# A change to a kernel

A Trainium2 kernel in Tile. Each change is traced through the code before it is run; then its result is given, and at the end why.

## The inputs

From the reference program:

~~~python
D_MODEL = 1024
BATCH = 1
SEQ = 512
DEPTH = 2
CHUNK = 64
Q_BLOCK = 128
ROPE_THETA = 10000.0
NORM_EPS = 1e-6
F32 = jnp.float32
SSM_HEAD_DIM = 64
SSM_HEADS = D_MODEL // SSM_HEAD_DIM
SSM_INNER = SSM_HEADS * SSM_HEAD_DIM
SSM_STATE = 128
SSM_GROUPS = 2
CONV_WIDTH = 4
SSM_CONV_CH = SSM_INNER + 2 * SSM_GROUPS * SSM_STATE
DIFF_HEAD_DIM = 64
DIFF_HEADS = D_MODEL // (2 * DIFF_HEAD_DIM)
DIFF_WIDTH = DIFF_HEADS * 2 * DIFF_HEAD_DIM
EVEN_SIZES = (SSM_INNER, SSM_CONV_CH, SSM_HEADS, DIFF_WIDTH, DIFF_WIDTH, DIFF_WIDTH)
EVEN_IN = SSM_INNER + SSM_CONV_CH + SSM_HEADS + 3 * DIFF_WIDTH
EVEN_MIX = SSM_INNER + DIFF_WIDTH
S5_WIDTH = D_MODEL // 2
S5_GROUP = 16
S5_GROUPS = S5_WIDTH // S5_GROUP
S5_STATE = 64
MLA_HEADS = 8
MLA_NOPE = 64
MLA_ROPE = 32
MLA_V = 64
MLA_Q_RANK = 384
MLA_KV_RANK = 256
MLA_WIDTH = MLA_HEADS * MLA_V
ODD_SIZES = (S5_WIDTH, MLA_Q_RANK, MLA_KV_RANK, MLA_ROPE)
ODD_IN = S5_WIDTH + MLA_Q_RANK + MLA_KV_RANK + MLA_ROPE
~~~

The reference program's inputs, by name, type and shape:

~~~text
x: float32 [1, 512, 1024]
positions: int32 [1, 512]
norm_mix: float32 [2, 1024]
ev_w_in: float32 [1, 1024, 5648]
ev_conv_w: float32 [1, 4, 1536]
ev_conv_b: float32 [1, 1536]
ev_dt_bias: float32 [1, 16]
ev_a_log: float32 [1, 16]
ev_d_skip: float32 [1, 16]
ev_gate_norm: float32 [1, 1024]
ev_lambdas: float32 [1, 4, 64]
ev_subln: float32 [1, 128]
ev_w_out: float32 [1, 2048, 1024]
od_w_in: float32 [1, 1024, 1184]
od_lam_re: float32 [1, 32, 64]
od_lam_im: float32 [1, 32, 64]
od_log_step: float32 [1, 32]
od_b_re: float32 [1, 32, 64, 16]
od_b_im: float32 [1, 32, 64, 16]
od_c_re: float32 [1, 32, 16, 64]
od_c_im: float32 [1, 32, 16, 64]
od_d_skip: float32 [1, 512]
od_w_glu: float32 [1, 512, 512]
od_b_glu: float32 [1, 512]
od_q_norm: float32 [1, 384]
od_w_uq: float32 [1, 384, 768]
od_kv_norm: float32 [1, 256]
od_w_ukv: float32 [1, 256, 1024]
od_w_out: float32 [1, 1024, 1024]
norm_ffn: float32 [2, 1024]
ffn_gate: float32 [2, 1024, 2816]
ffn_up: float32 [2, 1024, 2816]
ffn_down: float32 [2, 2816, 1024]
norm_final: float32 [1024]
~~~

## The kernel

This version passes the check below. Parts that the changes do not touch are left out, as marked.

~~~python
import math
from contextlib import ExitStack
import numpy as np
import concourse.bass as bass
import concourse.tile as tile
from concourse import mybir
from concourse._compat import with_exitstack
F32 = mybir.dt.float32
F32R = mybir.dt.float32r
BF16 = mybir.dt.bfloat16
I32 = mybir.dt.int32
AF = mybir.ActivationFunctionType
# ... lines 13 to 15 left out
P = 128
T = 512
# ... lines 18 to 24 left out
NEG = -1.0e30
# ... lines 26 to 42 left out
    for _ in range(n):
# ... lines 44 to 49 left out
def _chunks():
    c = {}
    def cols(c0, n=P):
        return np.arange(c0, c0 + n)
    def row(flat, name, mat, c0, ncol, k0=0, nk=8, per=2):
        us = [(mat, k0, nk, cols(c0 + j, min(P, ncol - j))) for j in range(0, ncol, P)]
        for j in range(0, len(us), per):
            c[f"{name}{j}"] = (flat, us[j:j + per])
    row("w0", "dt", "ev_w_in", 2560, 16)
    row("w0", "bc", "ev_w_in", 2048, 512, per=1)
    row("w0", "x", "ev_w_in", 1024, 1024)
    row("w0", "z", "ev_w_in", 0, 1024)
    for h in range(8):
        c[f"qk{h}"] = ("w0", [("ev_w_in", 0, 8, cols(o + P * h)) for o in (2576, 3600)])
# ... lines 64 to 68 left out
    for l in range(2):
        j0 = 0
        for p, nj in enumerate(PARTS):
            for j in range(j0, j0 + nj):
                c[f"g{l}_{j}"] = (f"f{l}", [(f"{n}{l}", 0, 8, cols(P * j)) for n in ("ffn_gate", "ffn_up")])
            row(f"f{l}", f"d{l}_{p}_", f"ffn_down{l}", 0, D, j0, nj)
# ... lines 75 to 79 left out
    def heads(per, h0, nh, c0, n):
        return np.concatenate([cols(per * h + c0, n) for h in range(h0, h0 + nh)])
# ... lines 82 to 92 left out
CHUNKS = _chunks()
CH, WLEN = {}, {}
for _k, (_f, _p) in CHUNKS.items():
    _n = [nk * len(cc) for _, _, nk, cc in _p]
    CH[_k] = (_f, WLEN.get(_f, 0), _n)
    WLEN[_f] = WLEN.get(_f, 0) + P * sum(_n)
def _bc(ap, shape, axis):
    return ap.unsqueeze(axis).broadcast_to(shape)
class Trunk:
    def __init__(self, ctx, tc, a, out):
        self.ctx, self.tc, self.nc, self.a, self.out = ctx, tc, tc.nc, a, out
        self.n = 0
    def nm(self, s):
        self.n += 1
        return f"{s}_{self.n}"
    def pool(self, ctx, name, bufs=1, space=None):
        kw = {} if space is None else {"space": space}
        return ctx.enter_context(self.tc.tile_pool(name=name, bufs=bufs, **kw))
    def t(self, pool, shape, tag, dt=F32, bufs=None):
        kw = {} if bufs is None else {"bufs": bufs}
        return pool.tile(shape, dt, tag=tag, name=self.nm(tag), **kw)
# ... lines 114 to 119 left out
    def ps(self, tag):
        return self.t(self.pp[tag], [P, T], tag)
    def sm_tile(self):
        return self.ps("tp")
    def wload(self, key):
        flat, off, n = CH[key]
        raw = self.t(self.wraw, [P, 2048], "raw")
        self.nc.sync.dma_start(out=raw[:, :sum(n)],
                               in_=self.a[flat][off:off + P * sum(n)].rearrange("(p n) -> p n", p=P))
        return raw
    def wsplit(self, raw, o, nk, cw, keep=None):
        nc = self.nc
        n = nk * cw
        if keep is None:
            hi, lo = (self.t(self.whl, [P, 1024], x, F32R) for x in ("whi", "wlo"))
        else:
            hi, lo = (self.t(self.finp, [P, n], f"{x}{keep}", F32R) for x in ("kh", "kl"))
        nc.scalar.copy(out=hi[:, :n], in_=raw[:, o:o + n])
        nc.vector.tensor_tensor(out=lo[:, :n], in0=raw[:, o:o + n], in1=hi[:, :n].bitcast(F32), op=ALU.subtract)
        return [x[:, :n].rearrange("p (k c) -> p k c", k=nk) for x in (hi, lo)]
    def mm3(self, ps, hi, lo, k0, xs, m, start=True, stop=True):
        nc = self.nc
        n = len(xs)
        for j, (xh, xl) in enumerate(xs):
# ... lines 144 to 147 left out
    def unit(self, key, sub, xs, evac, tags=("mm",), body=None, keep=None):
        _, _, nk, cc = CHUNKS[key][1][sub]
        return {"key": key, "sub": sub, "nk": nk, "m": len(cc), "xs": xs, "evac": evac, "tags": tags, "body": body,
                "keep": keep}
# ... lines 152 to 154 left out
    def prep(self, u):
        if "w" in u:
            return
        if u["keep"] in self.kept:
            u["w"] = self.kept[u["keep"]]
            return
# ... lines 161 to 169 stand in the diff
        else:
            tag = u["tags"][self.n_unit % len(u["tags"])]
            self.n_unit += 1
            ps = self.ps(tag)
            hi, lo = u["w"]
            self.mm3(ps[:u["m"], :], hi, lo, 0, u["xs"](), u["m"])
            if self.held is None:
# ... lines 177 to 188 left out
    def later(self, n, *fs):
        for j, f in enumerate(fs):
            self.queue.append([n * (j + 1), f])
    def flush(self):
        while self.queue:
            x = min(self.queue, key=lambda y: y[0])
            self.queue.remove(x)
            x[1]()
    def release(self):
        held, self.held = self.held, None
        for evac, ps in held:
            evac(ps)
# ... lines 201 to 211 stand in the diff
        self.flush()
    @staticmethod
    def weave(us, fs):
        out, k = [], 0
        for n, u in enumerate(us):
            out.append(u)
            while k < len(fs) and k * len(us) < (n + 1) * len(fs):
# ... lines 219 to 221 left out
    def stat_add(self, st, src, pool=None, tag="sacc"):
        nc = self.nc
        if st["acc"] is None:
            st["acc"] = self.t(pool or self.stp, [P, T], tag)
            nc.scalar.activation(out=st["acc"], in_=src, func=AF.Square)
        else:
# ... lines 228 to 233 stand in the diff
        nc = self.nc
        t = self.t(self.stp, [P, w], tag + "t", I32)
        nc.vector.tensor_scalar(out=t, in0=ms.bitcast(I32), scalar1=1, scalar2=None, op0=ALU.logical_shift_right)
        y = self.t(self.stp, [P, w], tag + "y", I32)
        nc.vector.tensor_scalar(out=y, in0=t, scalar1=-1.0, scalar2=float(0x5f3759df), op0=ALU.mult, op1=ALU.add)
# ... lines 239 to 242 left out
        V = nc.vector
        V.tensor_tensor(out=u, in0=cur, in1=cur, op=ALU.mult)
        V.tensor_tensor(out=u, in0=u, in1=ms, op=ALU.mult)
        V.tensor_scalar(out=v, in0=u, scalar1=0.375, scalar2=-1.25, op0=ALU.mult, op1=ALU.add)
        V.tensor_tensor(out=v, in0=v, in1=u, op=ALU.mult)
        V.scalar_tensor_tensor(out=r, in0=v, scalar=1.875, in1=cur, op0=ALU.add, op1=ALU.mult)
        V.tensor_tensor(out=u, in0=r, in1=r, op=ALU.mult)
        V.scalar_tensor_tensor(out=u, in0=u, scalar=-0.5, in1=ms, op0=ALU.mult, op1=ALU.mult)
        V.scalar_tensor_tensor(out=r, in0=u, scalar=1.5, in1=r, op0=ALU.add, op1=ALU.mult)
        return r
    def rstd_tm(self, acc, n, tag="rs", pre=None, scale=1.0):
        nc = self.nc
        ps = self.sm_tile()
# ... lines 256 to 259 left out
        if pre is None:
# ... lines 261 to 268 left out
    def rstd_row(self, rtm, dst=None):
        nc = self.nc
        ps = self.sm_tile()
# ... lines 272 to 274 left out
        if dst is None:
            return ps
        nc.scalar.copy(out=dst, in_=ps)
        return dst
    def split_x(self, pool, tag, src, g, tags=None):
        nc = self.nc
        th, tl = tags or (tag + "h", tag + "l")
        hi = self.t(pool, [P, T], th, F32R)
        lo = self.t(pool, [P, T], tl, F32R)
        if g is None:
            nc.scalar.copy(out=hi, in_=src)
            nc.vector.tensor_tensor(out=lo, in0=src, in1=hi.bitcast(F32), op=ALU.subtract)
        else:
            nc.scalar.activation(out=hi, in_=src, func=AF.Identity, scale=g)
            nc.vector.scalar_tensor_tensor(out=lo, in0=src, scalar=g, in1=hi.bitcast(F32), op0=ALU.mult,
# ... lines 290 to 294 left out
    def norm_done(self, E, also=None):
        if self.held is None:
# ... lines 297 to 299 left out
        def two():
            E["rbc"] = self.t(self.stp, [P, T], "rbc")
            self.rstd_row(E["rtm"], E["rbc"])
            self.release()
            if also is not None:
                also()
        self.later(1, one, two)
    def setup(self):
        nc, ctx = self.nc, self.ctx
        cp = self.cp = self.pool(ctx, "const")
        self.stp = self.pool(ctx, "stp")
        pad = self.pool(ctx, "pad")
        self.hp = self.pool(ctx, "hp")
        self.xnp = self.pool(ctx, "xnp")
        self.tmp = self.pool(ctx, "tmp")
        self.wraw = self.pool(ctx, "wraw", 2)
        self.whl = self.pool(ctx, "whl", 2)
# ... lines 317 to 323 stand in the diff
        nc.scalar.dma_start(out=self.par_sb, in_=self.a["par"])
        nc.scalar.dma_start(out=self.cst_sb, in_=self.a["cst"])
        self.ident = self.cst("ident")
        self.ones = self.t(cp, [P, P], "ones")
        nc.gpsimd.memset(self.ones, 1.0)
        self.mrow = self.t(cp, [1, P], "mrow", BF16)
        nc.gpsimd.memset(self.mrow[:, 0:64], 1.0)
        nc.gpsimd.memset(self.mrow[:, 64:128], 0.0)
        self.nrow = self.t(cp, [1, 64], "nrow", BF16)
        nc.gpsimd.memset(self.nrow, NEG)
        self.rowb = self.t(cp, [P, 32], "rowb")
        nc.scalar.dma_start(out=self.rowb, in_=self.a["rowp"].broadcast_to([P, 32]))
        self.sel = self.t(cp, [64, 16], "sel", F32R)
        nc.scalar.copy(out=self.sel, in_=self.cst("sel")[0:64, :])
        self.halfpi = self.t(cp, [P, 1], "hpi")
        nc.gpsimd.memset(self.halfpi, math.pi / 2)
        self.h = [self.t(self.hp, [P, T], f"h{i}") for i in range(KD)]
        self.xn = [None] * KD
    def load_x(self):
        nc = self.nc
        for i in range(KD):
            nc.sync.dma_start(out=self.h[i], in_=self.a["xt"][i * P:(i + 1) * P, :])
            if i == 3:
                self.raws["bc0"] = self.wload("bc0")
# ... lines 348 to 359 left out
    def run(gen):
        for _ in gen:
            pass
    def turns(self, f, ang, tmp, w=T, pool=False):
        v = self.nc.vector
        e = self.nc.gpsimd if pool else v
        hi, lo, g, r = tmp
# ... lines 367 to 369 left out
        for n, (src, c) in enumerate(((hf, INV2PI[0]), (lo, INV2PI[0]), (hf, INV2PI[1]))):
            yield
            v.tensor_scalar(out=g, in0=src, scalar1=c, scalar2=None, op0=ALU.mult)
# ... lines 373 to 378 left out
        yield
# ... lines 380 to 388 left out
    def rope_tables(self, cos, sin, invf, sg, tmp, pool=False):
        nc = self.nc
        posi = tmp[0].bitcast(I32)
        self.tc.keep_in_program_order(nc.scalar.dma_start(out=posi, in_=self.a["positions"].broadcast_to([P, T])))
# ... lines 393 to 395 left out
        yield from self.turns(cos, ang, tmp[2:5] + [tmp[0]], T, pool)
        yield
# ... lines 398 to 403 left out
    def even(self, E):
        nc, a = self.nc, self.a
        V, A, G, PE = nc.vector, nc.scalar, nc.gpsimd, nc.tensor
        ident = self.ident
        xs8 = lambda: self.xn
        ctx = ExitStack()
        sp = ssp = None
        def t2(tag, dt=F32, bufs=None):
            return self.t(sp, [P, T], tag, dt, bufs)
        def sm(tag, w=64, dt=F32, bufs=None):
            return self.t(ssp, [P, w], "s_" + tag, dt, bufs)
        def start():
            nonlocal sp, ssp
            sp, ssp = self.pool(ctx, "ev"), self.pool(ctx, "evs")
            self.load_x()
            self.held = []
        def first_norm():
# ... lines 421 to 425 left out
            self.rope = {n: self.t(self.cp, [P, T], "rope_" + n) for n in ("cos", "sin")}
            tq = [t2("qa0", F32R if i == 2 else F32, 2) for i in range(2)]
            tq += [t2("qa1", F32R if i == 0 else F32, 2) for i in range(2)] + [t2("k2", bufs=2)]
            E["rope"] = self.rope_tables(self.rope["cos"], self.rope["sin"], self.cst("if64"), self.cst("sg64"), tq, True)
        def rope_step():
            next(E["rope"], None)
# ... lines 432 to 552 left out
            ps = self.ps("po")
# ... lines 554 to 562 left out
            ps = self.ps("sc")
# ... lines 564 to 579 left out
        def pair_out(i, eb, ms):
            g = i // 4
            py, po = self.ps("po"), self.ps("po")
# ... lines 583 to 622 left out
        W = {}
        ov = [None] * 8
        def v_part(p, half):
            def f_(hi, lo):
                for n in range(2):
                    ps = self.ps("mm" if p or half else "sc")
                    if half == 0:
                        vt[2 * p + n] = t2(f"md{2 + n}") if p % 2 else t2("vt", bufs=2)
                    v = vt[2 * p + n]
                    for b in (2 * n, 2 * n + 1):
                        cs, bs = slice((b % 2) * 256, (b % 2) * 256 + 256), slice(b * P, (b + 1) * P)
                        for k in range(4):
                            xh, xl = self.xn[4 * half + k]
                            PE.matmul(ps[:, cs], lhsT=xh[:, bs], rhs=hi[:, k, :], start=k == 0, stop=False)
                            PE.matmul(ps[:, cs], lhsT=xl[:, bs], rhs=hi[:, k, :], start=False, stop=False)
                            PE.matmul(ps[:, cs], lhsT=xh[:, bs], rhs=lo[:, k, :], start=False, stop=k == 3)
                    for b in (2 * n, 2 * n + 1):
                        cs, r = slice((b % 2) * 256, (b % 2) * 256 + 256), E["rtm"][:, b:b + 1]
                        if half == 0:
                            A.activation(out=v[:, cs], in_=ps[:, cs], func=AF.Identity, scale=r)
                        else:
                            V.scalar_tensor_tensor(out=v[:, cs], in0=ps[:, cs], scalar=r, in1=v[:, cs],
                                                   op0=ALU.mult, op1=ALU.add)
# ... lines 646 to 658 left out
        def ev_q(hd):
            def f_(ps):
                r = rope(ps, 0.125)
                qa = [t2(f"qa{c}", F32R, 2) for c in range(2)]
                for c in range(2):
                    A.copy(out=qa[c][R[c], :], in_=r[R[c], :])
                    V.tensor_tensor(out=qa[c][R[1 - c], :], in0=r[R[c], :], in1=qa[c][R[c], :].bitcast(F32),
                                    op=ALU.subtract)
                qs[hd] = qa
            return f_
        def ev_k(hd):
            def f_(ps):
                r = rope(ps, 1.0)
                k1 = [t2(f"k1{c}", F32R, 2) for c in range(2)]
                k2 = t2("k2", F32R, 2)
                for c in range(2):
                    A.copy(out=k1[c][R[c], :], in_=r[R[c], :])
                    A.copy(out=k1[c][R[1 - c], :], in_=r[R[c], :])
                    V.tensor_tensor(out=k2[R[c], :], in0=r[R[c], :], in1=k1[c][R[c], :].bitcast(F32),
                                    op=ALU.subtract)
                ks[hd] = (k1, k2)
            return f_
        def scores(hd, qb):
# ... lines 682 to 688 left out
            pp = W["pp", hd, qb] = [t2(((("md1", "xs7"), ("hs12", "pp1")) if hd > 2 else (("md1", "fx0"), ("fx1", "pp1")))[c][qb % 2])
                                    for c in range(2)]
            for c in range(2):
                ps = self.ps("sc")
# ... lines 693 to 698 left out
            rr = sm("rr", 1, bufs=2)
# ... lines 700 to 704 left out
        def flip(hd, qb):
            n = (qb + 1) * P
            pp = W["pp", hd, qb]
# ... lines 708 to 712 left out
        def attend(hd, qb):
            if qb == 3:
                W["po", hd] = self.ps("po")
                W["sq", hd] = sm("sq", 4, bufs=2)
            po, s2, pt = W["po", hd], W["sq", hd], W["pt", hd, qb]
# ... lines 718 to 759 left out
        L = lambda f, *x: (lambda: f(*x))
        mt = ("mm", "sc")
        ux = self.units("x", 8, xs8, ev_xbc)
        items = [start] + self.units("dt", 1, xs8, ev_dt, tags=mt) + [first_norm]
        items += self.units("bc", 4, xs8, ev_xbc, 1, tags=mt, j0=8)
        rs = rope_step
# ... lines 766 to 778 left out
        def stage(n):
            def f_():
                if 0 <= n - 2 < 32:
                    flip(*steps[n - 2])
                if 0 <= n - 3 < 32:
                    attend(*steps[n - 3])
                if n >= 8 and n % 4 == 0:
                    attend_end(n // 4 - 2)
                if n < 32:
                    scores(*steps[n])
# ... lines 789 to 806 left out
    def ffn(self, l, E, gain, back=None):
        nc, a = self.nc, self.a
        V, A, G = nc.vector, nc.scalar, nc.gpsimd
        ctx = ExitStack()
# ... lines 811 to 826 left out
        items, j0 = [], 0
        for pi, nj in enumerate(PARTS):
# ... lines 829 to 841 left out
            if last and gain == "nfin":
                def du(i, hfs):
                    return self.unit(f"d{l}_{pi}_{i - i % 2}", i % 2, None, None, body=self.last_down(i, hfs, F),
                                     keep=i or None)
# ... lines 846 to 857 left out
    def last_down(self, i, hfs, F):
        nc = self.nc
        n = 256 * len(hfs)
        def f_(hi, lo):
            ps = self.ps("mm")
            cs = slice(256 * hfs[0], 256 * hfs[0] + n)
            self.mm3(ps[:, 0:n], hi, lo, 0, [(x[:, cs], y[:, cs]) for x, y in F["hid"]], P)
            h = self.h[i][:, cs]
            nc.vector.tensor_tensor(out=h, in0=h, in1=ps[:, 0:n], op=ALU.add)
            for hf in hfs:
                self.last_norm(i, hf)
# ... lines 869 to 892 left out
        ps = self.ps('sc')
# ... lines 894 to 910 left out
        V = self.nc.vector
# ... lines 912 to 915 left out
        V.tensor_scalar(out=y, in0=x, scalar1=-87.3, scalar2=88.3, op0=ALU.max, op1=ALU.min)
        V.tensor_scalar(out=n, in0=y, scalar1=1.0 / math.log(2.0), scalar2=MAGIC, op0=ALU.mult, op1=ALU.add)
        V.tensor_scalar(out=n, in0=n, scalar1=MAGIC, scalar2=None, op0=ALU.subtract)
        V.scalar_tensor_tensor(out=r, in0=n, scalar=-0.693359375, in1=y, op0=ALU.mult, op1=ALU.add)
        V.scalar_tensor_tensor(out=r, in0=n, scalar=2.12194440e-4, in1=r, op0=ALU.mult, op1=ALU.add)
        V.tensor_scalar(out=y, in0=r, scalar1=1.0 / 5040, scalar2=1.0 / 720, op0=ALU.mult, op1=ALU.add)
# ... lines 922 to 924 left out
        V.tensor_scalar(out=n, in0=n, scalar1=127.0, scalar2=None, op0=ALU.add)
        V.tensor_copy(out=i, in_=n)
        V.tensor_scalar(out=i, in0=i, scalar1=23, scalar2=None, op0=ALU.logical_shift_left)
        V.tensor_tensor(out=y, in0=y, in1=i.bitcast(F32), op=ALU.mult)
        return y
    def s5_prep(self, sp, tp):
        nc = self.nc
        V, A, G, PE = nc.vector, nc.scalar, nc.gpsimd, nc.tensor
        S = self.s5 = {}
        nc.gpsimd.memset(self.t(tp, [P, PAD5], "pad5")[:, 0:1], 0.0)
        raw = self.t(tp, [P, 4, 16, 16], "bcraw")
# ... lines 936 to 943 left out
        V.tensor_tensor(out=xr, in0=lre, in1=dl, op=ALU.mult)
        V.tensor_tensor(out=th, in0=lim, in1=dl, op=ALU.mult)
# ... lines 946 to 950 left out
        V.tensor_scalar(out=f4, in0=f, scalar1=4.0, scalar2=None, op0=ALU.mult)
        self.wrap(f4, sm("t3"))
        f4h, f4l = sm("f4h", F32R), sm("f4l")
        V.tensor_copy(out=f4h, in_=f4)
        V.tensor_tensor(out=f4l, in0=f4, in1=f4h.bitcast(F32), op=ALU.subtract)
# ... lines 956 to 961 left out
        V.tensor_tensor(out=pw[:, 0, 1, :], in0=r1, in1=cs, op=ALU.mult)
        V.tensor_tensor(out=pw[:, 1, 1, :], in0=r1, in1=sn, op=ALU.mult)
# ... lines 964 to 974 left out
        r4 = S["r4"] = self.t(self.stp, [P, 16], "s5r4")
        V.tensor_tensor(out=r4, in0=r1, in1=r1, op=ALU.mult)
        V.tensor_tensor(out=r4, in0=r4, in1=r4, op=ALU.mult)
        yield
        am, li, den, co = sm("am"), sm("li"), sm("den"), self.t(tp, [P, 2, 4, 16], "p_co")
        V.tensor_scalar(out=am, in0=pw[:, 0, 1, :], scalar1=-1.0, scalar2=None, op0=ALU.add)
        V.tensor_tensor(out=den, in0=lre, in1=lre, op=ALU.mult)
        V.tensor_tensor(out=li, in0=lim, in1=lim, op=ALU.mult)
        V.tensor_tensor(out=den, in0=den, in1=li, op=ALU.add)
        V.reciprocal(out=den, in_=den)
        V.tensor_scalar(out=li, in0=lim, scalar1=-1.0, scalar2=None, op0=ALU.mult)
        c0r, c0i = sm("c0r"), sm("c0i")
        cmul(c0r, c0i, am, pw[:, 1, 1, :], lre, li)
        V.tensor_tensor(out=co[:, 0, 3, :], in0=c0r, in1=den, op=ALU.mult)
        V.tensor_tensor(out=co[:, 1, 3, :], in0=c0i, in1=den, op=ALU.mult)
# ... lines 990 to 992 left out
        yield
        S["b"] = [[None] * 4 for _ in range(2)]
        S["cx"] = [[None] * 4 for _ in range(2)]
        S["tt"], S["rc"], S["rs"] = [None] * 4, [None] * 4, [None] * 4
        tmps = [self.t(tp, [P, 4, 16], f"p_x{n}") for n in range(2)]
        def expand(dst, cre, cim, n, src, neg):
            for j in range(n):
                for ri in range(2):
                    x, y = src[ri], src[1 - ri]
                    V.tensor_tensor(out=tmps[0], in0=src[0], in1=_bc((cre if ri == 0 else cim)(j), [P, 4, 16], 2),
                                    op=ALU.mult)
                    V.tensor_tensor(out=tmps[1], in0=src[1], in1=_bc((cim if ri == 0 else cre)(j), [P, 4, 16], 2),
                                    op=ALU.mult)
                    for g in range(2):
                        rows = slice(64 * g, 64 * g + 64)
                        o = dst[ri][rows, :, j, 16 * g:16 * g + 16]
                        if ri == 0:
                            V.tensor_tensor(out=o, in0=tmps[0][rows], in1=tmps[1][rows], op=ALU.subtract)
                        elif neg:
# ... lines 1012 to 1015 left out
        for Q in range(4):
            q0 = 4 * Q
            e = [self.t(tp, [P, 4, 4, 32], f"p_e{ri}") for ri in range(2)]
            cx = [self.t(sp, [P, 4, 5, 32], f"cx{ri}{Q}") for ri in range(2)]
# ... lines 1020 to 1023 left out
            yield
            expand(cx, lambda j: pw[:, 0, j, q0:q0 + 4], lambda j: pw[:, 1, j, q0:q0 + 4], 5,
                   [raw[:, 2, q0:q0 + 4, :], raw[:, 3, q0:q0 + 4, :]], True)
            yield
            for ri in range(2):
                ps = self.sm_tile()
                for q in range(4):
                    PE.transpose(ps[:, q * P:(q + 1) * P], e[ri][:, q].rearrange("p i c -> p (i c)"), self.ident)
                S["b"][ri][Q] = self.t(sp, [P, T], f"b{ri}{Q}")
                A.copy(out=S["b"][ri][Q], in_=ps)
                S["cx"][ri][Q] = cx[ri]
            pk = self.sm_tile()
            for ri in range(2):
                for q in range(4):
                    PE.matmul(pk[32 * q:32 * q + 32, 0:P], lhsT=e[ri][:, q, 3, :],
                              rhs=cx[ri][:, q, 0:4, :].rearrange("p j c -> p (j c)"), start=ri == 0, stop=ri == 1)
            tt = S["tt"][Q] = self.t(sp, [P, 4, P], f"tt{Q}")
            G.memset(tt, 0.0)
            for i in range(4):
                for q in range(4):
                    A.copy(out=tt[32 * i:32 * i + 32, q, 32 * i:P], in_=pk[32 * q:32 * q + 32, 0:P - 32 * i])
            yield
            c_, s_ = self.t(sp, [P, 4, P], f"rc{Q}"), self.t(sp, [P, 4, P], f"rs{Q}")
            ci = _bc(cidx, [P, 4, P], 1)
            V.tensor_tensor(out=s_, in0=_bc(f4h.bitcast(F32)[:, q0:q0 + 4], [P, 4, P], 2), in1=ci, op=ALU.mult)
            V.tensor_scalar(out=c_, in0=s_, scalar1=MAGIC, scalar2=MAGIC, op0=ALU.add, op1=ALU.subtract)
            V.tensor_tensor(out=s_, in0=s_, in1=c_, op=ALU.subtract)
            V.tensor_tensor(out=c_, in0=_bc(f4l[:, q0:q0 + 4], [P, 4, P], 2), in1=ci, op=ALU.mult)
            V.tensor_tensor(out=c_, in0=c_, in1=s_, op=ALU.add)
            self.wrap(c_, s_)
            yield
            rt = self.t(tp, [P, 4, P], "p_rt")
            A.activation(out=s_, in_=c_, func=AF.Sin, scale=2.0 * math.pi)
            A.activation(out=rt, in_=c_, func=AF.Abs)
            A.activation(out=c_, in_=rt, func=AF.Sin, bias=self.halfpi, scale=-2.0 * math.pi)
            S["rc"][Q], S["rs"][Q] = c_, s_
            yield
        self.rope = {n: self.t(self.cp, [P, T], "rope_" + n) for n in ("cos", "sin")}
        b4 = raw.rearrange("p a q h -> p (a q h)")
        tq = [x.rearrange("p a b c -> p (a b c)") for x in e]
        tq += [self.t(tp, [P, 4, P], "p_rt", F32R).rearrange("p a b -> p (a b)"), b4[:, 0:T], b4[:, T:2 * T]]
        yield from self.rope_tables(self.rope["cos"], self.rope["sin"], self.cst("if32"), self.cst("sg32"), tq)
    def odd(self, E):
        nc, a = self.nc, self.a
        V, A, G, PE = nc.vector, nc.scalar, nc.gpsimd, nc.tensor
        ident = self.ident
        xs8 = lambda: self.xn
        ctx = ExitStack()
        sp = None
# ... lines 1073 to 1078 stand in the diff
        def t5(tag, dt=F32):
            return self.t(E["s5p"], [P, T], tag, dt)
        u4, yf = [None] * 4, [None] * 4
        def ev_u(Q, ps):
            us = t2("us", bufs=2)
# ... lines 1084 to 1098 stand in the diff
                              rhs=u4[Q][:, q, :], start=True, stop=True)
            c_, s_ = (S[n][Q].rearrange("p q c -> p (q c)") for n in ("rc", "rs"))
            t = [t2(x, F32R if Q == 1 else F32) if Q < 3 else t5(x)
                 for x in (("t0", "t1", "t2", "t3"), ("cq1h", "cq1l", "cq2h", "cq2l"), ("t0", "t1", "t2", "t3"),
                           ("rc0", "rs0", "rc1", "rs1"))[Q]]
            if Q == 1:
                t = [x.bitcast(F32) for x in t]
            V.tensor_tensor(out=t[0], in0=pb[0], in1=c_, op=ALU.mult)
            V.tensor_tensor(out=t[1], in0=pb[1], in1=s_, op=ALU.mult)
            V.tensor_tensor(out=t[2], in0=pb[1], in1=c_, op=ALU.mult)
# ... lines 1109 to 1120 stand in the diff
                hr, hi = t2("hr", shape=[P, 4, P]), t2("hi", shape=[P, 4, P])
            G.memset(hr[:, :, 0:1], 0.0)
            G.memset(hi[:, :, 0:1], 0.0)
            V.tensor_tensor(out=hr[:, :, 1:P], in0=v4(t[0]), in1=v4(c_), op=ALU.mult)
            G.tensor_tensor(out=v4(t[1]), in0=v4(t[2]), in1=v4(s_), op=ALU.mult)
            V.tensor_tensor(out=hi[:, :, 1:P], in0=v4(t[2]), in1=v4(c_), op=ALU.mult)
# ... lines 1127 to 1135 stand in the diff
                PE.matmul(o, lhsT=S["tt"][Q][:, q, :], rhs=u4[Q][:, q, :], start=True, stop=False)
                PE.matmul(o, lhsT=S["cx"][0][Q][:, q, 1:5, :].rearrange("p j c -> p (j c)"), rhs=hr[:, q, :],
                          start=False, stop=False)
                PE.matmul(o, lhsT=S["cx"][1][Q][:, q, 1:5, :].rearrange("p j c -> p (j c)"), rhs=hi[:, q, :],
                          start=False, stop=True)
            yy = t2("us", bufs=2)
            for q in range(4):
                sl = slice(q * P, (q + 1) * P)
                V.scalar_tensor_tensor(out=yy[:, sl], in0=u4[Q][:, q, :], scalar=self.par("d4", 4 * Q + q),
# ... lines 1145 to 1154 stand in the diff
            def f_(j, ps):
                lst[j] = self.split_x(sp, f"{tag}{j}", ps, self.par(gain, j))
                if tag == "cq":
                    self.stat_add(st_, ps, sp, "scq")
                else:
                    self.stat_add(st_, ps)
            return f_
        def rot(raw, n, dst):
            sw = t2("hi")
            V.stream_shuffle(out=sw[0:n], in_=raw[0:n], mask=[(k + 16) % 32 for k in range(32)])
            G.tensor_tensor(out=dst, in0=raw[0:n], in1=self.rope["cos"][0:n], op=ALU.mult)
            V.tensor_tensor(out=sw[0:n], in0=sw[0:n], in1=self.rope["sin"][0:n], op=ALU.mult)
            G.tensor_tensor(out=dst, in0=dst, in1=sw[0:n], op=ALU.add)
        def ev_kr(_, ps):
            x = t2("us", bufs=2)[0:32, :]
            V.tensor_tensor(out=x, in0=ps[0:32, :], in1=E["rbc"][0:32, :], op=ALU.mult)
            E["krot"] = t5("cx10")[0:32, :]
            rot(x, 32, E["krot"])
        def rows_k():
            E["rk"] = self.rstd_tm(sk_["acc"], 256, "rk", E["rtm"])
        def rows_k2():
            E["rkb"] = self.rstd_row(E["rk"], self.t(self.stp, [P, T], "sacc"))
        def rows_q():
            E["rq"] = self.rstd_tm(sq_["acc"], 384, "rq", E["rtm"], 96.0 ** -0.5)
        def rows_q2():
            E["rqb"] = self.rstd_row(E["rq"], t2("scq"))
        vt = [None] * 4
        def values(hi, lo):
            for b in range(4):
                ps = self.ps("sc")
                bs = slice(b * P, (b + 1) * P)
                for k in range(2):
                    PE.matmul(ps, lhsT=ck[k][0][:, bs], rhs=hi[:, k, :], start=k == 0, stop=False)
                    PE.matmul(ps, lhsT=ck[k][1][:, bs], rhs=hi[:, k, :], start=False, stop=False)
                    PE.matmul(ps, lhsT=ck[k][0][:, bs], rhs=lo[:, k, :], start=False, stop=k == 1)
                vt[b] = t5(f"b0{b}")
                A.activation(out=vt[b], in_=ps, func=AF.Identity, scale=E["rk"][:, b:b + 1])
        qr, qk = [None, None], [None] * 4
        def ev_qr(half):
            def f_(ps):
                x = t2("us", bufs=2)
                V.tensor_tensor(out=x, in0=ps, in1=E["rqb"], op=ALU.mult)
                qr[half] = t5(f"tt{2 + half}")
                rot(x, P, qr[half])
            return f_
        def ev_qk(m, n):
# ... lines 1201 to 1207 stand in the diff
                    h4 = (2 * m + hh) % 4
                    src = qr[m // 2][32 * h4:32 * h4 + 32, :] if n == 0 else E["krot"]
                    A.copy(out=x[hh][64:96, :], in_=src)
            return f_
        yd = [None] * 4
        W = {}
        def scores(m, qb):
            n = (qb + 1) * P
            nm, ss, rr = (self.t(self.stp, [P, 2], x, bufs=2) for x in ("nmx", "ssum", "rsum"))
# ... lines 1217 to 1232 stand in the diff
            pt = W["pt", m, qb] = [t5(f"tt{hh}") if qb % 2 else t2(f"u4{hh}") for hh in range(2)]
            for hh in range(2):
                tp = self.sm_tile()
                for kb in range(qb + 1):
                    PE.transpose(tp[:, kb * P:(kb + 1) * P], pp[hh][:, kb * P:(kb + 1) * P], ident)
                (A.copy if hh else V.tensor_copy)(out=pt[hh][:, :n], in_=tp[:, :n])
        def attend(m, qb):
            if qb == 3:
                W["po", m] = self.ps("po")
            po, pt = W["po", m], W["pt", m, qb]
            for kb in range(qb + 1):
                for hh in range(2):
                    h = 2 * m + hh
                    PE.matmul(po[64 * hh:64 * hh + 64, qb * P:(qb + 1) * P], lhsT=vt[kb][:, 64 * h:64 * h + 64],
                              rhs=pt[hh][:, kb * P:(kb + 1) * P], start=kb == 0, stop=kb == qb)
            if qb:
                return
            hi, lo = (t5(f"cx{n}{3 - m}", F32R) for n in range(2))
            A.copy(out=hi, in_=po)
            V.tensor_tensor(out=lo, in0=po, in1=hi.bitcast(F32), op=ALU.subtract)
            yd[m] = (hi, lo)
        yh, yc = [None] * 4, [None] * 4
        def y_split(Q):
            yh[Q] = self.split_x(self.xnp, f"x{Q}", yf[Q], None)
        def ev_glu(j, ps):
            sg = t2("us", bufs=2)
            A.activation(out=sg, in_=ps, func=AF.Sigmoid, bias=self.par("bglu", j))
            V.tensor_tensor(out=sg, in0=sg, in1=yf[j], op=ALU.mult)
            hi, lo = t2(f"t{j}", F32R), t2(("hr", "hi", "u42", "u43")[j], F32R)
            perm = sg.rearrange("p (i c) -> p c i", i=4)
            hv, lv = (x.rearrange("p (c i) -> p c i", i=4) for x in (hi, lo))
            A.copy(out=hv, in_=perm)
# ... lines 1265 to 1272 left out
        L = lambda f, *x: (lambda *y: f(*x, *y))
        mt = ("mm", "sc")
        uu = self.units("u", 4, xs8, ev_u, tags=mt)
        uck = self.units("ck", 2, xs8, ev_c(ck, "ck", sk_, "kn"))
        ec = ev_c(cq, "cq", sq_, "qn")
        ucq = self.units("cq", 2, xs8, ec) + [self.unit("cr", 0, xs8, L(ec, 2))]
        ukr = [self.unit("cr", 1, xs8, L(ev_kr, 0))]
        lq, lk = lambda: cq, lambda: ck
        def uqr(half):
            return self.unit(("vq", "qn0")[half], (1, 4)[half], lq, ev_qr(half))
# ... lines 1283 to 1292 stand in the diff
                if 0 <= n - 2 < 16:
                    flip(*steps[n - 2])
                if 0 <= n - 3 < 16:
                    attend(*steps[n - 3])
                if n < 16:
                    scores(*steps[n])
            return f_
        ug = self.units("gl", 4, lambda: yh, ev_glu, 4)
        uc = self.units("yc", 8, lambda: yc, ev_oc, 4)
        at = [stage(n) for n in range(19)]
        items += [L(y_split, Q) for Q in range(4)] + ug + at[:4]
        items += self.weave(uqk(2), at[4:8])
        items += self.weave(uc[:3] + uqk(3), at[8:12])
        items += self.weave(uc[3:], at[12:])
        items += self.units("yd", 8, lambda: yd, ev_od, 4)
        items += [self.flush, ctx.close]
        return items
@with_exitstack
def tile_trunk(ctx, tc, a, out):
    k = Trunk(ctx, tc, a, out)
# ... lines 1313 to 1315 left out
    def open_s5():
        E2["s5p"] = k.pool(c2, "s5")
        E2["prep"] = k.s5_prep(E2["s5p"], k.pool(c3, "s5t"))
        E1["st"] = E0["st2"]
    def back():
        next(E2["prep"], None)
    def close_s5t():
        for _ in E2["prep"]:
# ... lines 1324 to 1331 left out
    items = k.even(E0) + [open_s5] + k.ffn(0, E1, "nm1", back) + [close_s5t]
# ... lines 1333 to 1336 left out
def _cols(v):
    return np.ascontiguousarray(np.asarray(v).reshape(-1, P).T)
def pack(i):
    i = {k: np.asarray(v) for k, v in i.items()}
    f = np.float32
    par = np.zeros((P, NPAR), f)
    def put(n, v):
        o, w = PAR[n]
        par[:v.shape[0], o:o + w] = v
# ... lines 1346 to 1353 left out
    put("dsk", _cols(np.repeat(i["ev_d_skip"][0], 64)))
    put("sub", _cols(i["ev_subln"][0]))
    put("lam", i["ev_lambdas"][0].T)
# ... lines 1357 to 1361 left out
    put("lst", _cols(np.repeat(i["od_log_step"][0], 64)))
    put("d4", np.tile(i["od_d_skip"][0].reshape(16, 32).T, (4, 1)))
    cst = np.zeros((P, NCST), f)
# ... lines 1365 to 1367 left out
    r = np.arange(P)
    putc("ident", np.eye(P))
    mask = (r[:, None] <= r[None, :]).astype(f)
    cidx = np.ascontiguousarray(np.broadcast_to(r[None, :], (P, P))).astype(f)
    if64 = (10000.0 ** (-np.arange(32) * (2.0 / 64))).astype(f)
    if32 = (10000.0 ** (-np.arange(16) * (2.0 / 32))).astype(f)
    putc("if64", if64[r % 32][:, None])
    putc("if32", if32[r % 16][:, None])
# ... lines 1376 to 1387 stand in the diff
    flat = {}
    for f_, parts in CHUNKS.values():
        flat.setdefault(f_, []).append(np.concatenate(
            [mats[n][k0 * P:(k0 + nk) * P, cc].reshape(nk, P, -1).transpose(1, 0, 2).reshape(P, -1)
             for n, k0, nk, cc in parts], axis=1).ravel())
    for f_, v in flat.items():
        arrays[f_] = np.concatenate(v)
    return {k: np.ascontiguousarray(v) for k, v in arrays.items()}
def _t16(v):
    return v.reshape(16, P, 16).transpose(1, 0, 2).reshape(P, 256)
def kernel(**inputs):
# ... lines 1399 to 1404 left out
    for n, v in arrays.items():
        feed[f"in_{n}_dram"] = v
        aps[n] = nc.dram_tensor(f"in_{n}_dram", v.shape, mybir.dt.from_np(v.dtype), kind="ExternalInput").ap()
    out = nc.dram_tensor("out_0_dram", (T, D), F32, kind="ExternalOutput").ap()
# ... lines 1409 to 1411 left out
    return r.results[0]["out_0_dram"].reshape(1, T, D)
~~~

## The check

Each version is built for the chip and then run in the instruction-level simulator with its race detector on. The run must end, and the outputs must be finite and agree with the reference within bounds. A version can fail by a data race, a semaphore race, a deadlock, NaN or inf, wrong values, a read of memory that it has not written, or a refusal by the build. The simulator fills memory that was never written with NaN and refuses most reads of bytes that still belong to an earlier tile. Tile gives a tile its slot at its first write; tiles of one tag take their slots in the order in which the code first writes them, while other ready work may be reordered; a deadlock over slots is found when the kernel is built.

## Change 1, to the kernel above

~~~diff
--- before.py
+++ after.py
@@ -161,9 +161,16 @@
         if u["key"] not in self.raws:
             self.raws[u["key"]] = self.wload(u["key"])
         o = sum(CH[u["key"]][2][:u["sub"]])
+        self.left[u["key"]] -= 1
         u["w"] = self.wsplit(self.raws[u["key"]], o, u["nk"], u["m"], u["keep"])
         if u["keep"] is not None:
             self.kept[u["keep"]] = u["w"]
+    def fetch(self):
+        for k in self.order:
+            if k not in self.raws:
+                if sum(self.left[x] > 0 for x in self.raws) >= 2:
+                    return
+                self.raws[k] = self.wload(k)
     def compute(self, u):
         if u["body"] is not None:
             u["body"](*u["w"])
@@ -201,11 +208,18 @@
     def drive(self, items):
         us = [x for x in items if isinstance(x, dict)]
         nxt = {id(u): v for u, v in zip(us, us[1:])}
+        seen = set()
+        for u in us:
+            if u["keep"] is None or u["keep"] not in seen:
+                self.left[u["key"]] = self.left.get(u["key"], 0) + 1
+            seen.add(u["keep"])
+        self.order = list(self.left)
         self.prep(us[0])
         for x in items:
             if isinstance(x, dict):
                 if id(x) in nxt:
                     self.prep(nxt[id(x)])
+                self.fetch()
                 self.compute(x)
             else:
                 x()
@@ -228,6 +242,12 @@
             sq = self.t(self.tmp, [P, T], "sq")
             nc.scalar.activation(out=sq, in_=src, func=AF.Square)
             self.padd(st["acc"], st["acc"], sq)
+    def regroup(self, out, src):
+        d = self.t(self.dram, [P, T], "regroup", bufs=4)
+        self.nc.sync.dma_start(out=d, in_=src)
+        for i in range(4):
+            self.nc.sync.dma_start(out=out[32 * i:32 * i + 32],
+                                   in_=d.rearrange("(q p) (i c) -> p i q c", q=4, i=4)[:, i])
     def padd(self, out, x, y, op=ALU.add):
         self.nc.gpsimd.tensor_tensor(out=out, in0=x, in1=y, op=op)
     def rsqrt_small(self, ms, w, tag):
@@ -317,7 +337,7 @@
         nc.gpsimd.memset(self.t(pad, [P, PAD], "pad")[:, 0:1], 0.0)
         self.pp = {n: self.pool(ctx, "ps_" + n, b, PSUM) for n, b in (("mm", 2), ("sc", 2), ("tp", 2), ("po", 2))}
         self.n_unit = 0
-        self.raws, self.kept = {}, {}
+        self.raws, self.kept, self.left = {}, {}, {}
         self.queue, self.held = [], None
         self.cst_sb = self.t(cp, [P, NCST], "cst")
         self.par_sb = self.t(cp, [P, NPAR], "par")
@@ -1073,6 +1093,7 @@
         def start():
             nonlocal sp
             sp = self.pool(ctx, "od")
+            self.dram = self.pool(ctx, "swap", space=bass.MemoryType.DRAM)
             self.norm_done(E)
         def t2(tag, dt=F32, bufs=None, shape=None):
             return self.t(sp, shape or [P, T], tag, dt, bufs)
@@ -1084,15 +1105,12 @@
             V.tensor_tensor(out=us.rearrange("p (i c) -> p i c", i=4), in0=ps.rearrange("p (c i) -> p i c", i=4),
                             in1=E["rbc"].rearrange("p (c i) -> p i c", i=4), op=ALU.mult)
             u4[Q] = t2(f"u4{Q}", shape=[P, 4, P])
-            for q in range(4):
-                for i in range(4):
-                    (A.copy if i % 2 else V.tensor_copy)(out=u4[Q][32 * i:32 * i + 32, q, :],
-                                                         in_=us[32 * q:32 * q + 32, i * P:(i + 1) * P])
+            self.regroup(u4[Q], us)
         def v4(x):
             return x.rearrange("p (q c) -> p q c", q=4)[:, :, 0:P - 1]
         def s5a(Q):
             S = self.s5
-            pb = [self.ps("sc") for _ in range(2)]
+            pb = [self.ps("po") for _ in range(2)]
             for ri in range(2):
                 for q in range(4):
                     PE.matmul(pb[ri][:, q * P:(q + 1) * P], lhsT=S["b"][ri][Q][:, q * P:(q + 1) * P],
@@ -1109,12 +1127,13 @@
             V.tensor_tensor(out=t[3], in0=pb[0], in1=s_, op=ALU.mult)
             self.padd(t[0], t[0], t[1])
             self.padd(t[2], t[2], t[3], ALU.subtract)
+            yield
             for q in range(4):
                 for x in (t[0], t[2]):
                     V.tensor_tensor_scan(x[:, q * P:(q + 1) * P],
                                          S["r4"][:, 4 * Q + q:4 * Q + q + 1].broadcast_to([P, P]),
                                          x[:, q * P:(q + 1) * P], 0.0, op0=ALU.mult, op1=ALU.add)
-            c_, s_ = (S[n][Q].rearrange("p q c -> p (q c)") for n in ("rc", "rs"))
+            yield
             if Q % 2:
                 hr, hi = (t5(f"b{ri}{Q // 2}").rearrange("p (q c) -> p q c", q=4) for ri in range(2))
             else:
@@ -1127,9 +1146,7 @@
             G.tensor_tensor(out=v4(t[3]), in0=v4(t[0]), in1=v4(s_), op=ALU.mult)
             V.tensor_tensor(out=hr[:, :, 1:P], in0=hr[:, :, 1:P], in1=v4(t[1]), op=ALU.subtract)
             G.tensor_tensor(out=hi[:, :, 1:P], in0=hi[:, :, 1:P], in1=v4(t[3]), op=ALU.add)
-            self.later(2, lambda: s5b(Q, hr, hi))
-        def s5b(Q, hr, hi):
-            S = self.s5
+            yield
             ps = self.ps("sc")
             for q in range(4):
                 o = ps[:, q * P:(q + 1) * P]
@@ -1145,10 +1162,7 @@
                                        in1=ps[:, sl], op0=ALU.mult, op1=ALU.add)
             A.activation(out=yy, in_=yy, func=AF.Gelu_apprx_tanh)
             yf[Q] = t2(f"yf{Q}")
-            for j in range(4):
-                for q in range(4):
-                    (A.copy if q % 2 else V.tensor_copy)(out=yf[Q][32 * q:32 * q + 32, j * P:(j + 1) * P],
-                                                         in_=yy[32 * j:32 * j + 32, q * P:(q + 1) * P])
+            self.regroup(yf[Q].rearrange("p (j c) -> p j c", j=4), yy)
         cq, ck = [None] * 3, [None] * 2
         sq_, sk_ = {"acc": None}, {"acc": None}
         def ev_c(lst, tag, st_, gain):
@@ -1201,7 +1215,13 @@
             def f_(ps):
                 if n == 0:
                     qk[m] = [None, None]
-                x = qk[m][n] = [t5(f"{('b1', 'rc')[n]}{2 * (m % 2) + hh}") for hh in range(2)]
+                if m < 2:
+                    x = [t5(f"{('b1', 'rc')[n]}{2 * (m % 2) + hh}") for hh in range(2)]
+                    for hh in range(2):
+                        A.dma_start(out=x[hh][96:100, :], in_=a["cmask"][4 * n:4 * n + 4, :])
+                else:
+                    x = qk[m - 2][n]
+                qk[m][n] = x
                 for hh in range(2):
                     rw = slice(64 * hh, 64 * hh + 64)
                     V.tensor_tensor(out=x[hh][0:64, :], in0=ps[rw, :], in1=E[("rqb", "rkb")[n]][rw, :], op=ALU.mult)
@@ -1217,16 +1237,14 @@
             pp = W["pp", m, qb] = [t5(f"rs{2 * (qb % 2) + hh}") for hh in range(2)]
             for hh in range(2):
                 ps = self.ps("sc")
-                PE.matmul(ps[:, :n], lhsT=qk[m][0][hh][0:96, qb * P:(qb + 1) * P], rhs=qk[m][1][hh][0:96, :n],
-                          start=True, stop=False)
-                PE.matmul(ps[:, n - 64:n], lhsT=self.mrow, rhs=self.nrow, start=False, stop=True)
+                PE.matmul(ps[:, :n], lhsT=qk[m][0][hh][0:100, qb * P:(qb + 1) * P],
+                          rhs=qk[m][1][hh][0:100, :n], start=True, stop=True)
                 V.tensor_reduce(out=nm[:, hh:hh + 1], in_=ps[:, :n], axis=AX.X, op=ALU.max, negate=True)
                 A.activation(out=pp[hh][:, :n], in_=ps[:, :n], func=AF.Exp, bias=nm[:, hh:hh + 1],
                              accum_out=ss[:, hh:hh + 1])
             V.reciprocal(out=rr, in_=ss)
-            for hh, e in enumerate((V, G)):
-                e.tensor_scalar(out=pp[hh][:, :n], in0=pp[hh][:, :n], scalar1=rr[:, hh:hh + 1], scalar2=None,
-                                op0=ALU.mult)
+            V.tensor_scalar(out=pp[0][:, :n], in0=pp[0][:, :n], scalar1=rr[:, 0:1], scalar2=None, op0=ALU.mult)
+            A.mul(out=pp[1][:, :n], in_=pp[1][:, :n], mul=rr[:, 1:2])
         def flip(m, qb):
             n = (qb + 1) * P
             pp = W["pp", m, qb]
@@ -1283,10 +1301,18 @@
         def uqk(m):
             return [self.unit(f"qn{m - m % 2}", 2 * (m % 2) + n, (lq, lk)[n], ev_qk(m, n)) for n in range(2)]
         uv = self.unit("vq", 0, None, None, body=values)
-        items = [start] + uu
-        items += [L(s5a, 0), uck[0], L(s5a, 1), uck[1], lambda: self.later(1, rows_k, rows_k2), ucq[0], L(s5a, 2),
-                  ucq[1], ucq[2], L(s5a, 3), lambda: self.later(1, rows_q, rows_q2)] + ukr
-        items += [uv, uqr(0)] + uqk(0) + uqk(1) + [uqr(1)]
+        gens = {}
+        def s5(*Qs):
+            def f_():
+                for Q in Qs:
+                    if Q not in gens:
+                        gens[Q] = s5a(Q)
+                    next(gens[Q], None)
+            return f_
+        items = [start] + uu[:3] + [s5(0), uu[3], s5(0), uck[0], s5(1, 0), uck[1], lambda: self.later(1, rows_k, rows_k2),
+                                    s5(1), ucq[0], s5(1), s5(0), ucq[1], s5(2), ucq[2], s5(2, 1),
+                                    lambda: self.later(1, rows_q, rows_q2)]
+        items += ukr + [s5(3, 2), uv, s5(3, 2), uqr(0), s5(3)] + uqk(0) + [s5(3)] + uqk(1) + [uqr(1)]
         steps = [(m, qb) for m in range(4) for qb in (3, 2, 1, 0)]
         def stage(n):
             def f_():
@@ -1376,12 +1402,16 @@
     tp = f(2.0 * math.pi)
     putc("sg64", np.where(r % 64 < 32, -tp, tp)[:, None])
     putc("sg32", np.where(r % 32 < 16, -tp, tp)[:, None])
+    cm = np.zeros((8, T), f)
+    for b in range(4):
+        cm[b, P * b:P * b + 64] = 1.0
+        cm[4 + b, P * b + 64:P * b + P] = NEG
     putc("sel", (r[:, None] % 32 == np.arange(16)[None, :]) & (r[:, None] < 64))
     rowp = np.concatenate([i["ev_dt_bias"][0], i["ev_a_log"][0]])[None, :]
     bc = np.concatenate([_t16(i["od_b_re"][0]), _t16(i["od_b_im"][0]),
                          _t16(i["od_c_re"][0].transpose(0, 2, 1)), _t16(i["od_c_im"][0].transpose(0, 2, 1))], axis=1)
     arrays = {"xt": i["x"][0].T, "positions": i["positions"], "par": par, "cst": cst, "mask": mask, "cidx": cidx,
-              "rowp": rowp, "s5bc": bc}
+              "rowp": rowp, "s5bc": bc, "cmask": cm}
     mats = {n: i[n][0] for n in ("ev_w_in", "ev_w_out", "od_w_in", "od_w_glu", "od_w_uq", "od_w_ukv", "od_w_out")}
     for n in ("ffn_gate", "ffn_up", "ffn_down"):
         mats[n + "0"], mats[n + "1"] = i[n]
~~~

### Trace

1. The diff in order.
- `prep`/`fetch`/`drive`: `self.left` counts the unsplit units per key, and weights of tag `raw` (2 slots) load ahead.
- `regroup`: a DRAM tile [128,512], `bufs=4`, one DMA in and four out.
- `setup`: `left` is created. `start`: pool `swap` in DRAM.
- `ev_u`: 16 copies become `regroup(u4[Q], us)`.
- `s5a`: `pb` moves from `sc` to `po` (2 banks). The body becomes a generator with three yields, and `s5b` is its fourth part.
- `yf[Q]`: 16 copies become `regroup`.
- `ev_qk`: rows 96:100 come from `cmask`. Tiles of m=2,3 reuse those of m=0,1.
- `scores`: contraction over 100 rows replaces the `mrow`/`nrow` matmul. The second normalisation moves to ScalarE.
- Item list: the s5 parts are placed between units.
- `pack`: `cmask` (8,512).

2. Does `fetch` request a third `raw` tile while two are needed? It stops when two keys in `raws` still have `left > 0`. `prep` decrements just before `wsplit` traces the split. A later load therefore only displaces a key whose last split is already traced. With a `keep` that repeats, only the first unit is counted, and `prep` returns early for the others. For `keep=None`, the test `u["keep"] is None or ...` counts every unit. The release comes from traced reads, so the slot can turn over.

3. Does `regroup` move the same bytes? Old: `u4[32i:32i+32, q, :] = us[32q:32q+32, iP:(i+1)P]`. New: `d.rearrange("(q p) (i c) -> p i q c", q=4, i=4)[:, i]` gives [32,4,128], with element (p,q,c) = d[32q+p, 128i+c]. That is the same. For `yf`, old `yf[32q.., jP..] = yy[32j.., qP..]`. New with i as the output block: out[32i+p, q, c] = yy[32q+p, 128i+c], the same after renaming. The SBUF side steps partitions only in dim 0, which the Trainium skill's DMA page requires. The DRAM tile is a Tile tile, so its write and four reads are tracked and ordered by semaphores.

4. Is the mask equivalent? Query row b is 1.0 at 128b..128b+63, and key row b is NEG at 128b+64..128b+127. For qb=1, n=256: queries 128..191 against keys 192..255 get 1·(-1e30); keys 64..127 have NEG in row 0, where these queries hold 0, so the product is 0. Old: `mrow` ones in 0:64, columns n-64:n. Equal. For qb=0 and qb=3 it is the same with b=0 and b=3. Rows 96..99 are written by the ScalarE-queue DMA for m=0,1 and kept for m=2,3, where only rows 0:96 are rewritten. K=100 fits 128.

5. Is reuse of `qk[m - 2][n]` safe? `uqk(2)` follows `at[:4]`, which traced the four `scores(0, ·)`. `uqk(3)` is woven with `at[8:12]`, after the `scores(1, ·)` of `at[4:8]`. Writes then wait on earlier reads of the same tile. This closes.

6. Run the generator calls per Q. Parts: P0 (matmuls, products), P1 (scan), P2 (`hr`, `hi`), P3 (output matmuls, `yf`).
- Q=0: after `uu[:3]`, after `uu[3]`, in `s5(1, 0)`, in the `s5(0)` before `ucq[1]`. Four calls.
- Q=1: `s5(1, 0)`, after `uck[1]`, after `ucq[0]`, `s5(2, 1)`. Four.
- Q=2: after `ucq[1]`, `s5(2, 1)`, `s5(3, 2)`, `s5(3, 2)`. Four.
- Q=3: `s5(3, 2)` before `uv`; `s5(3, 2)` after `uv`; `s5(3)` after `uqr(0)`; `s5(3)` after `uqk(0)`. Four.

7. Does Q=1 clobber `cq1h`? Its `t` tiles use `cq1h..cq2l`. Their last reads are in P2, after `ucq[0]`, and `ucq[1]` writes the new `cq1h` later. Its `hr`, `hi` use `b00`, `b10`, last read by Q=0's P0. P3 of Q=1 comes before `uv`, so `vt[0]` on `b00` follows. This closes. Q=2 takes `t0..t3` and `hr`, `hi` after Q=0's P3. This closes too.

8. Q=3: P0 takes `rc0, rs0, rc1, rs1`, whose earlier contents are last read in P2 of Q=0 and Q=1, both earlier. P2 then does `hr, hi = (t5(f"b{ri}{Q // 2}")...)`, that is, tags `b01` and `b11`. Who holds `b01` then? `values` runs at `uv`, between P0 and P2 of Q=3, and writes `vt[b] = t5(f"b0{b}")`; `vt[1]` is on `b01`. The pool is `k.pool(c2, "s5")`, default `bufs=1`. So the first write of `hr` (`G.memset(hr[:, :, 0:1], 0.0)`) must wait until `vt[1]` is released, after its last reader.

9. Which readers? `attend(m, qb)` uses `lhsT=vt[kb][...]` with kb=1 for qb ≥ 1, for all m up to 3. So `hr` of Q=3 waits for attention of every head pair. Could the scheduler simply run attention first, as other ready work may be reordered? That depends on what attention needs. `scores(0, 3)` needs `qk[0][0][1]`, which is `t5("b11")` in `uqk(0)`.

10. Who holds `b11` before that tile? The code order of first writes is S["b"][1][1], then `hi` of Q=3 (P2), then x of `uqk(0)`. The last reader of `hi` is in P3, `rhs=hi[:, q, :]`, traced after `uqk(0)`. That matmul ends an accumulation group whose middle member reads `hr[:, q, :]`. P2 also writes `hr` on `b01`, which is waiting.

11. The chain: `hr` (`b01`) waits for release of `vt[1]`; that waits for `attend`; that needs `pp` and hence `scores(0, ·)`; those need x on `b11`; that waits for release of `hi` of Q=3; that needs P3's matmuls, which need `hr`. The cycle is closed by one-slot tags and data dependencies, whatever the reordering. In the previous order `s5a(3)` allocated `hr` before `uv`, and `s5b` was queued with `later(2)`.

12. Remaining places. `pb` on `po`: two banks, read in P0, and no attention tile opens until the stages. `A.mul` on `pp[1]` has a [P,1] scalar and SBUF operands, legal on ScalarE. `qr[0]` on `tt2` follows P3 of Q=2, and `qr[1]` on `tt3` follows P3 of Q=3.

13. Weighing: mask, regrouping and prefetch hold on the printed lines. The `b01`/`b11` slot cycle is certain on every schedule and is met when the kernel is built, ahead of any numeric result. A slot deadlock is the forecast.

Verdict before the run: it deadlocks (chance of passing: 4 in 100).

### Result

The version deadlocked.

~~~text
DeadlockException: Deadlock detected!
Tile rc3_1603_8553 (needed by I-8555, InstDMACopy from kernel.py::1221) is waiting for a slot of tag 'rc3' of pool 's5' (bufs=1); all of that tag's slots are held by rc3_1270_6652.
Tile b11_1583_8465 (needed by I-8467, InstDMACopy from kernel.py::1221) is waiting for a slot of tag 'b11' of pool 's5' (bufs=1); all of that tag's slots are held by b11_1578_8441.
Tile rc0_1587_8483 (needed by I-8485, InstDMACopy from kernel.py::1221) is waiting for a slot of tag 'rc0' of pool 's5' (bufs=1); all of that tag's slots are held by rc0_1548_8315.
Tile b01_1577_8440 (needed by I-8442, InstMemset from kernel.py::1141) is waiting for a slot of tag 'b01' of pool 's5' (bufs=1); all of that tag's slots are held by b01_1560_8357.
Tile raw_1600_8543 (needed by I-8544, InstDMACopy from kernel.py::127) is waiting for a slot of tag 'raw' of pool 'wraw' (bufs=2); all of that tag's slots are held by raw_1524_8175, raw_1556_8339.
Tile mm_1595_8521 (needed by I-8522, InstMatmult from kernel.py::145) is waiting for a slot of tag 'mm' of pool 'ps_mm' (bufs=2); all of that tag's slots are held by mm_1581_8454, mm_1586_8476.
Tile whi_1598_8539 (needed by I-8541, InstTensorCopy from kernel.py::137) is waiting for a slot of tag 'whi' of pool 'whl' (bufs=2); all of that tag's slots are held by whi_1584_8472, whi_1593_8517.
If the tiles on a line above must be live at the same time, raise bufs= for their tag or give some of them another tag.
  line 1439, in kernel: with _tile.TileContext(nc) as tc:
~~~

## Trying a fix

Steps 8 to 11 found it: `b01_1577_8440` is Q=3's `hr`, blocked by `vt[1]`, `b01_1560_8357`; `b11_1583_8465` waits for `hi`, `b11_1578_8441`. Both last parts must precede `uv`: otherwise `vt[1]` awaits P3, whose later `sc` tile awaits the banks that `values` holds.

~~~diff
--- before.py
+++ after.py
@@ -1313,5 +1313,5 @@
                                     s5(1), ucq[0], s5(1), s5(0), ucq[1], s5(2), ucq[2], s5(2, 1),
                                     lambda: self.later(1, rows_q, rows_q2)]
-        items += ukr + [s5(3, 2), uv, s5(3, 2), uqr(0), s5(3)] + uqk(0) + [s5(3)] + uqk(1) + [uqr(1)]
+        items += ukr + [s5(3, 2), s5(3, 2), s5(3), s5(3), uv, uqr(0)] + uqk(0) + uqk(1) + [uqr(1)]
         steps = [(m, qb) for m in range(4) for qb in (3, 2, 1, 0)]
         def stage(n):
~~~

Each generator still gets four calls, and Q=3 now writes and last reads `b01` and `b11` before `vt[1]` and the query tile take them. Q=2's `hi` still lies between the `rot` of `ukr` and that of `uqr(0)`, and the unit order is unchanged, so the queued row steps should keep their places. No tile is added. The remaining risk is a race or wrong values in the regrouping or the mask, which the build fault hid. Chance of passing: 85 in 100.

The patched version passed the check.

The run confirms that the order of parts was the fault; the patched version was not run on a chip. The patch cures the fault and keeps the rest of the change, but gives up the spacing of Q=3's parts among `uv`, `uqr(0)` and `uqk(0)`. "Both last parts must precede `uv`" is false: `values` would hold one of two `sc` banks, for b=1, and P3 could take the other. The forecast's row steps rest on left-out lines. Tags of their own for Q=3's `hr` and `hi` would also break this cycle, where memory has room for them; that was not tried.

## Why change 1 failed

The rule comes from the code and the build's message: a tag with one slot in pool `s5` serves its tiles in the order of first writes, so a tile whose release depends on a later tile of that tag closes a cycle. What has to come ahead of `uv` is P2 of Q=3, which takes both slots. Before the change `L(s5a, 3)` stood there and took them in time.

On a chip. The build stops while the instructions are being ordered, so no program exists and nothing reaches a chip.

The trace in hindsight. The forecast was right, by the real cause; steps 8 to 11 decided it. The call counts in step 6 recount to four per Q, and they stay four in the patched version. That version keeps the mask rows, the regrouping through DRAM, the prefetch and `pb` on `po`, so the check found no fault in the doubts closed in steps 2 to 5, 7 and 12. The deciding steps rest on printed lines.

To carry over. When a kernel function is split into parts that run between other units, list for every tag the new order of first writes, and check that no tile's release depends, directly or through waits for slots of other tags and pools, on a later tile that can get no slot of its tag before that release.
